# Reworked reduction and write-out of the later modulation rows (`mod_rows`), with a wider `ones` operand

A Trainium2 kernel in Tile, reviewed for correctness before it was run.

## The reference

~~~python
import math
import jax, jax.numpy as jnp
from jax import lax
import numpy as np
D_MODEL = 1024
BATCH = 1
SEQ = 512
DEPTH = 1
HEAD_DIM = 64
DIL_GROUPS = ((128, 1), (512, 4), (2048, 16))
N_DIL_GROUPS = 3
HEADS_PER_GROUP = 8
DIL_WIDTH = N_DIL_GROUPS * HEADS_PER_GROUP * HEAD_DIM
DIL_OUT = HEADS_PER_GROUP * HEAD_DIM
DIFF_HEADS = D_MODEL // (2 * HEAD_DIM)
DIFF_QK = DIFF_HEADS * 2 * HEAD_DIM
DIFF_V = DIFF_HEADS * 2 * HEAD_DIM
BLK = 128
NUM_BUCKETS = 32
MAX_DISTANCE = 2048
N_BIAS_HEADS = N_DIL_GROUPS * HEADS_PER_GROUP + DIFF_HEADS
IN_WIDTH = 3 * DIL_WIDTH + 2 * DIFF_QK + DIFF_V + 2 * D_MODEL
PEER_HEADS = 8
PEER_DQ = 256
PEER_DK = PEER_DQ // 2
N_KEYS = 128
N_EXPERTS = N_KEYS * N_KEYS
PEER_TOPK = 16
PEER_CHUNK = 128
NORM_EPS = 1e-6
SUBLN_EPS = 1e-5
NEG_INF = -1e30
kernel_name = 'hybrid_dilated_diff_peer_block'
def rmsnorm(x, g, eps=NORM_EPS):
    xf = x.astype(jnp.float32)
    y = xf * lax.rsqrt(jnp.mean(xf * xf, axis=-1, keepdims=True) + eps)
    return (y * g.astype(jnp.float32)).astype(x.dtype)
def t5_bucket(dist):
    max_exact = NUM_BUCKETS // 2
    d = jnp.maximum(dist, 0)
    ratio = jnp.log(jnp.maximum(d, 1).astype(jnp.float32) / max_exact) / math.log(MAX_DISTANCE / max_exact)
    large = jnp.minimum(max_exact + (ratio * (NUM_BUCKETS - max_exact)).astype(jnp.int32), NUM_BUCKETS - 1)
    return jnp.where(d < max_exact, d, large)
def dilated_group(q, k, v, bias_tab, n_back, r):
    b, s, h, dh = q.shape
    L = s // r
    Lp = -(-L // BLK) * BLK
    nb = Lp // BLK
    def strided(a):
        a = a.reshape(b, L, r, h, dh).transpose(0, 2, 1, 3, 4)
        a = jnp.pad(a, ((0, 0), (0, 0), (0, Lp - L), (0, 0), (0, 0)))
        return a.reshape(b, r, nb, BLK, h, dh)
    def with_prev(a):
        prev = jnp.pad(a, ((0, 0), (0, 0), (1, 0), (0, 0), (0, 0), (0, 0)))[:, :, :nb]
        return jnp.concatenate([prev, a], axis=3)
    qs, ks, vs = strided(q), strided(k), strided(v)
    kw, vw = with_prev(ks), with_prev(vs)
    qi = jnp.arange(BLK)[:, None]
    kj = jnp.arange(2 * BLK)[None, :]
    delta = qi + BLK - kj
    blk = jnp.arange(nb)[:, None, None]
    valid = (delta >= 0) & (delta <= n_back) & ((blk > 0) | (kj >= BLK))
    bias = bias_tab[t5_bucket(delta * r)].astype(jnp.float32).transpose(2, 0, 1)
    logits = jnp.einsum('bmnqhd,bmnkhd->bmnhqk', qs, kw).astype(jnp.float32) * (dh ** -0.5) + bias
    logits = jnp.where(valid[:, None], logits, NEG_INF)
    mx = jnp.max(logits, axis=-1, keepdims=True)
    p = jnp.exp(logits - mx)
    den = jnp.sum(p, axis=-1, keepdims=True)
    o = jnp.einsum('bmnhqk,bmnkhd->bmnqhd', p / den, vw.astype(jnp.float32))
    lse = (mx + jnp.log(den))[..., 0].transpose(0, 1, 2, 4, 3)
    def unstrided(a):
        a = a.reshape((b, r, Lp) + a.shape[4:])[:, :, :L]
        a = jnp.swapaxes(a, 1, 2)
        return a.reshape((b, s) + a.shape[3:])
    return unstrided(o), unstrided(lse)
def diff_attention(q, k, v, bias_tab, lam, subln_g, lam_init):
    b, s, h, _, dh = q.shape
    nb = s // BLK
    kpos = jnp.arange(s)
    qblocks = jnp.moveaxis(q.reshape(b, nb, BLK, h, 2, dh), 1, 0)
    vf = v.astype(jnp.float32)
    def one_block(args):
        qb, n = args
        qpos = n * BLK + jnp.arange(BLK)
        dist = qpos[:, None] - kpos[None, :]
        bias = bias_tab[t5_bucket(dist)].astype(jnp.float32).transpose(2, 0, 1)
        logits = jnp.einsum('bqhtd,bkhtd->bthqk', qb, k).astype(jnp.float32) * (dh ** -0.5) + bias
        logits = jnp.where(dist >= 0, logits, NEG_INF)
        att = jax.nn.softmax(logits, axis=-1)
        w = att[:, 0] - lam * att[:, 1]
        return jnp.einsum('bhqk,bkhd->bqhd', w, vf)
    o = lax.map(one_block, (qblocks, jnp.arange(nb)))
    o = jnp.moveaxis(o, 0, 1).reshape(b, s, h, 2 * dh)
    o = rmsnorm(o, subln_g, SUBLN_EPS) * (1.0 - lam_init)
    return o.reshape(b, s, h * 2 * dh).astype(q.dtype)
def token_mixer(h, w_in, w_pa, w_pb, w_o, lq1, lk1, lq2, lk2, subln_g, rel_bias, lam_init):
    b, s, _ = h.shape
    proj = h @ w_in
    sizes = [DIL_WIDTH, DIL_WIDTH, DIL_WIDTH, DIFF_QK, DIFF_QK, DIFF_V, D_MODEL]
    cuts = [int(i) for i in np.cumsum(sizes)]
    qa, ka, va, qb, kb, vb, ga, gb = jnp.split(proj, cuts, axis=-1)
    shp_a = (b, s, N_DIL_GROUPS, HEADS_PER_GROUP, HEAD_DIM)
    qa, ka, va = qa.reshape(shp_a), ka.reshape(shp_a), va.reshape(shp_a)
    outs, lses = [], []
    for g, (window, dil) in enumerate(DIL_GROUPS):
        tab = rel_bias[:, g * HEADS_PER_GROUP:(g + 1) * HEADS_PER_GROUP]
        o, lse = dilated_group(qa[:, :, g], ka[:, :, g], va[:, :, g], tab, window // dil, dil)
        outs.append(o)
        lses.append(lse)
    wts = jax.nn.softmax(jnp.stack(lses, 0), axis=0)
    oa = jnp.sum(wts[..., None] * jnp.stack(outs, 0), axis=0).reshape(b, s, DIL_OUT).astype(h.dtype)
    lam = jnp.exp(jnp.sum(lq1 * lk1)) - jnp.exp(jnp.sum(lq2 * lk2)) + lam_init
    ob = diff_attention(qb.reshape(b, s, DIFF_HEADS, 2, HEAD_DIM), kb.reshape(b, s, DIFF_HEADS, 2, HEAD_DIM),
                        vb.reshape(b, s, DIFF_HEADS, 2 * HEAD_DIM), rel_bias[:, N_DIL_GROUPS * HEADS_PER_GROUP:],
                        lam, subln_g, lam_init)
    merged = jax.nn.sigmoid(ga) * (oa @ w_pa) + jax.nn.sigmoid(gb) * (ob @ w_pb)
    return merged @ w_o
def peer(h, w_q, sub_keys, u_tab, v_tab):
    b, s, d = h.shape
    t = b * s
    xt = h.reshape(t, d)
    q = (xt @ w_q).reshape(t, PEER_HEADS, 2, PEER_DK)
    sc = jnp.einsum('thpd,pkd->thpk', q, sub_keys).astype(jnp.float32)
    top_s, top_i = lax.top_k(sc, PEER_TOPK)
    cand_s = (top_s[:, :, 0, :, None] + top_s[:, :, 1, None, :]).reshape(t, PEER_HEADS, PEER_TOPK * PEER_TOPK)
    cand_id = (top_i[:, :, 0, :, None] * N_KEYS + top_i[:, :, 1, None, :]).reshape(t, PEER_HEADS, PEER_TOPK * PEER_TOPK)
    best_s, best_j = lax.top_k(cand_s, PEER_TOPK)
    ids = jnp.take_along_axis(cand_id, best_j, axis=-1)
    gates = jax.nn.softmax(best_s, axis=-1)
    nc = t // PEER_CHUNK
    def chunk(args):
        xc, idc, gc = args
        u = u_tab[idc]
        act = jax.nn.gelu(jnp.einsum('cd,chkd->chk', xc, u).astype(jnp.float32))
        vv = v_tab[idc]
        return jnp.einsum('chk,chkd->cd', (gc * act).astype(xc.dtype), vv)
    out = lax.map(chunk, (xt.reshape(nc, PEER_CHUNK, d),
                          ids.reshape(nc, PEER_CHUNK, PEER_HEADS, PEER_TOPK),
                          gates.reshape(nc, PEER_CHUNK, PEER_HEADS, PEER_TOPK)))
    return out.reshape(b, s, d)
def setup_inputs(seed: int = 0) -> dict:
    key = jax.random.key(seed)
    ks = jax.random.split(key, 21)
    f32 = jnp.float32
    def nrm(k, shape, std):
        return jax.random.normal(k, shape, f32) * std
    x = nrm(ks[0], (BATCH, SEQ, D_MODEL), 1.0)
    c = nrm(ks[1], (BATCH, D_MODEL), 1.0)
    w_ada = nrm(ks[2], (DEPTH, D_MODEL, 6 * D_MODEL), 0.5 * D_MODEL ** -0.5)
    b_ada = nrm(ks[3], (DEPTH, 6 * D_MODEL), 0.02)
    norm1_g = 1.0 + nrm(ks[4], (DEPTH, D_MODEL), 0.02)
    norm2_g = 1.0 + nrm(ks[5], (DEPTH, D_MODEL), 0.02)
    w_in = nrm(ks[6], (DEPTH, D_MODEL, IN_WIDTH), D_MODEL ** -0.5)
    w_proj_a = nrm(ks[7], (DEPTH, DIL_OUT, D_MODEL), DIL_OUT ** -0.5)
    w_proj_b = nrm(ks[8], (DEPTH, DIFF_V, D_MODEL), DIFF_V ** -0.5)
    w_out = nrm(ks[9], (DEPTH, D_MODEL, D_MODEL), D_MODEL ** -0.5)
    lam_q1 = nrm(ks[10], (DEPTH, HEAD_DIM), 0.1)
    lam_k1 = nrm(ks[11], (DEPTH, HEAD_DIM), 0.1)
    lam_q2 = nrm(ks[12], (DEPTH, HEAD_DIM), 0.1)
    lam_k2 = nrm(ks[13], (DEPTH, HEAD_DIM), 0.1)
    subln_g = 1.0 + nrm(ks[14], (DEPTH, 2 * HEAD_DIM), 0.02)
    rel_bias = nrm(ks[15], (NUM_BUCKETS, N_BIAS_HEADS), 0.5)
    peer_wq = nrm(ks[16], (DEPTH, D_MODEL, PEER_HEADS * PEER_DQ), D_MODEL ** -0.5)
    peer_subkeys = nrm(ks[17], (DEPTH, 2, N_KEYS, PEER_DK), PEER_DK ** -0.5)
    peer_u = nrm(ks[18], (DEPTH, N_EXPERTS, D_MODEL), D_MODEL ** -0.5)
    peer_v = nrm(ks[19], (DEPTH, N_EXPERTS, D_MODEL), PEER_HEADS ** -0.5)
    final_g = 1.0 + nrm(ks[20], (D_MODEL,), 0.02)
    return {'x': x, 'c': c, 'w_ada': w_ada, 'b_ada': b_ada, 'norm1_g': norm1_g, 'norm2_g': norm2_g,
            'w_in': w_in, 'w_proj_a': w_proj_a, 'w_proj_b': w_proj_b, 'w_out': w_out,
            'lam_q1': lam_q1, 'lam_k1': lam_k1, 'lam_q2': lam_q2, 'lam_k2': lam_k2, 'subln_g': subln_g,
            'rel_bias': rel_bias, 'peer_wq': peer_wq, 'peer_subkeys': peer_subkeys,
            'peer_u': peer_u, 'peer_v': peer_v, 'final_g': final_g}
def reference(x, c, w_ada, b_ada, norm1_g, norm2_g, w_in, w_proj_a, w_proj_b, w_out,
              lam_q1, lam_k1, lam_q2, lam_k2, subln_g, rel_bias, peer_wq, peer_subkeys,
              peer_u, peer_v, final_g):
    cond = jax.nn.silu(c)
    for l in range(DEPTH):
        lam_init = 0.8 - 0.6 * math.exp(-0.3 * l)
        mod = (cond @ w_ada[l] + b_ada[l])[:, None, :]
        sh1, sc1, g1, sh2, sc2, g2 = jnp.split(mod, 6, axis=-1)
        h = rmsnorm(x, norm1_g[l]) * (1.0 + sc1) + sh1
        x = x + g1 * token_mixer(h, w_in[l], w_proj_a[l], w_proj_b[l], w_out[l],
                                 lam_q1[l], lam_k1[l], lam_q2[l], lam_k2[l], subln_g[l], rel_bias, lam_init)
        h = rmsnorm(x, norm2_g[l]) * (1.0 + sc2) + sh2
        x = x + g2 * peer(h, peer_wq[l], peer_subkeys[l], peer_u[l], peer_v[l])
    return rmsnorm(x, final_g)
_drawn_inputs = setup_inputs
def setup_inputs(seed=0):
    import zlib
    import numpy as np
    out = dict(_drawn_inputs(seed))
    spreads = {}
    factors = {'b_ada': 3.475,
     'norm1_g': 8.0,
     'norm2_g': 23.494,
     'lam_q1': 200.0,
     'lam_q2': 41.864,
     'lam_k2': 22.992,
     'subln_g': 24.827,
     'final_g': 23.102}
    for name, (base, spread) in spreads.items():
        noise = np.random.default_rng([zlib.crc32(name.encode()), seed]).standard_normal(out[name].shape)
        drawn = base * np.exp(spread * noise) if base else spread * noise
        out[name] = __import__('jax').numpy.asarray(drawn.astype(out[name].dtype))
    for name, factor in factors.items():
        out[name] = (out[name] * factor).astype(out[name].dtype)
    return out
~~~

## The kernel before

This version passed the check below.

Parts that the change does not touch are left out, as marked.

~~~python
import math
from contextlib import ExitStack
import numpy as np
import concourse.bass as bass
import concourse.tile as tile
from concourse import mybir
from concourse.masks import make_identity
from concourse._compat import with_exitstack
F32 = mybir.dt.float32
F32R = mybir.dt.float32r
BF16 = mybir.dt.bfloat16
I32 = mybir.dt.int32
U32 = mybir.dt.uint32
AF = mybir.ActivationFunctionType
ALU = mybir.AluOpType
AX = mybir.AxisListType
PSUM = bass.MemoryType.PSUM
DRAM = bass.MemoryType.DRAM
P = 128
D = 1024
T = 512
KD = D // P
NT = T // P
DH = 64
NB = 32
NEG = -1e30
LAM_INIT = 0.8 - 0.6 * math.exp(-0.0)
LEN_A, LEN_D = 383, 639
OFF_B, OFF_C, OFF_D = LEN_A, LEN_A + LEN_D, LEN_A + 2 * LEN_D
LEN_ALL = LEN_A + 3 * LEN_D
N_TILES = 128
HW = 256
RATE = {"w": 2, "a": 0.75, "b": 2, "o1": 1.5, "q1": 1.25, "q0": 0, "r0": 0.5, "o0": 0, "pt": 2, "G": 0.45, "pG": 0.4,
        "c": 0.76}
EARLY = 8
RS = 1
FN = 0
XA = 4
TL = 1
AH = 2
AJ = 1
GT = 1
OT = 1
NPE = 56
H0 = 5
PRI = 1000
PECH = (2, 6)
MRATE = 0.7
MSTART = 10
O3 = 2
LOOK = 1
# ... lines 52 to 72 left out
def block(ctx, tc, x, cT, w_ada, bT, b_row, g1T, norm2_g, w_in, w_pa, w_pb, w_out, lq1, lk1, lq2, lk2,
          sublnT, rel_bias, w_q, skT, u_tab, uT, v_tab, final_g, sel, flip, out):
    nc = tc.nc
    sb = ctx.enter_context(tc.tile_pool(name="sb", bufs=1))
    dr = ctx.enter_context(tc.tile_pool(name="dr", bufs=1, space=DRAM))
    wp = ctx.enter_context(tc.tile_pool(name="wp", bufs=1))
    fr_guard = tc.tile_pool(name="fr", bufs=1)
    fr = fr_guard.__enter__()
    ps_guard = tc.tile_pool(name="ps", bufs=1, space=PSUM)
    pools = {"ps": ps_guard.__enter__()}
    def bank(nm, bufs):
        return lambda: pools["ps"].tile([P, 512], F32, name=nm, tag=nm, bufs=pools.get(nm, bufs))
    mm_ps, tp_ps, sc_ps, o_ps = bank("mm", 3), bank("tp", 2), bank("sc", 2), bank("ops", 1)
    def unit(nm, tag, bufs, dt=F32):
        return fr.tile([P, 1024], dt, name=nm, tag=tag, bufs=bufs)
    def shared(nm):
        return wp.tile([P, D], F32, name=nm, tag="wraw", bufs=7)
    ring_n = [0, 0, 0, 0]
    def place_of(kind, nm, dt=F32):
        if kind == 0:
            return wp.tile([P, 1024], dt, name=nm, tag="wraw", bufs=7)
        tag = ("", "whi", "wlo")[kind]
        ring_n[kind] += 1
        if ring_n[kind] % 3 == 0:
            return unit(nm, tag + "3", 1, dt)
        return wp.tile([P, 1024], dt, name=nm, tag=tag, bufs=2)
    def front_place(i):
        if i < 5:
            return shared("wa")
        if i < 11:
            return place_of(1 + (i + 1) % 2, "wa")
        if i < 13:
            return unit("wa", f"oa{i - 11}", 1)
        if i < 15:
            return fr.tile([P, 1280], F32, name="wa", tag="band", bufs=2)[:, 0:1024]
        return fr.tile([P, 1536], F32, name="wa", tag="tk")[:, 0:1024]
    def half2(nm):
        return fr.tile([P, 1280], F32, name=nm, tag="L", bufs=2)
    def half(nm, tag="h_k", bufs=2):
        return fr.tile([P, T], F32, name=nm, tag=tag, bufs=bufs)
    def vr(nm, dt=F32):
        return unit(nm, "v", 5, dt)
    def rows_of(src, nm, make, off=0):
        r = make(nm)
        nc.sync.dma_start(r, bass.AP(tensor=src.tensor, offset=src.offset + off, ap=[[0, P], [1, D]]))
        return r
    def rsqrt(v, n, nm):
        y = sb.tile([P, n], F32, name=f"rs_y_{nm}", tag=f"rsy{n}", bufs=2)
        t = sb.tile([P, n], F32, name=f"rs_t_{nm}", tag=f"rst{n}", bufs=2)
        i = sb.tile([P, n], I32, name=f"rs_i_{nm}", tag=f"rsi{n}", bufs=2)
        nc.vector.tensor_scalar(i, v.bitcast(I32), 1, None, op0=ALU.arith_shift_right)
        nc.vector.tensor_scalar(y.bitcast(I32), i, -1.0, float(0x5F3759DF), op0=ALU.mult, op1=ALU.add)
        if n == 1 and RS:
            h = sb.tile([P, 1], F32, name=f"rs_h_{nm}", tag="rsh", bufs=2)
            nc.vector.tensor_scalar(h, v, -0.5, None, op0=ALU.mult)
            for _ in range(3):
                nc.vector.tensor_scalar(t, y, y, h, op0=ALU.mult, op1=ALU.mult)
                nc.vector.tensor_scalar(y, t, 1.5, y, op0=ALU.add, op1=ALU.mult)
            return y
        for _ in range(3):
            nc.vector.tensor_mul(t, y, y)
            nc.vector.scalar_tensor_tensor(t, t, -0.5, v, op0=ALU.mult, op1=ALU.mult)
            nc.vector.scalar_tensor_tensor(y, t, 1.5, y, op0=ALU.add, op1=ALU.mult)
        return y
    ident = sb.tile([P, P], F32, name="ident")
    make_identity(nc, ident)
    ones = fr.tile([P, 1], F32, name="ones")
    nc.vector.memset(ones, 1.0)
    c_sb = fr.tile([P, KD], F32, name="c_sb")
    with tc.high_priority():
        nc.sync.dma_start(c_sb, cT)
    xrow = {}
    def load_x(b):
        for n in range(2 * b, 2 * b + 2):
            xrow[n] = vr(f"x{n}")
            nc.sync.dma_start(xrow[n], x[n * P:(n + 1) * P, :])
    with tc.high_priority():
        b_sb = fr.tile([P, 16], F32, name="b_sb")
        nc.sync.dma_start(b_sb, bT[:, 0:16])
        g1_sb = fr.tile([P, KD], F32, name="g1_sb")
        nc.sync.dma_start(g1_sb, g1T)
        sg_sb = fr.tile([P, 1], F32, name="sg_sb")
        nc.sync.dma_start(sg_sb, sublnT)
    cs = fr.tile([P, KD], F32, name="cs")
    nc.scalar.activation(cs, c_sb, AF.Tanh, scale=0.5)
    nc.vector.scalar_tensor_tensor(cs, cs, 1.0, c_sb, op0=ALU.add, op1=ALU.mult)
    nc.vector.tensor_scalar(cs, cs, 0.5, None, op0=ALU.mult)
    def load_ada(chunk, kh, unit):
        wa = unit.rearrange("p (k n) -> p k n", k=4)
        nc.sync.dma_start(wa, w_ada[512 * kh:512 * kh + 512, chunk * 256:(chunk + 1) * 256]
                          .rearrange("(k p) n -> p k n", p=P))
        return wa
    def mod_partial(kh, acc, wa):
        for k in range(4):
            c = cs[:, 4 * kh + k:4 * kh + k + 1]
            if kh == k == 0:
                nc.vector.tensor_scalar(acc, wa[:, 0, :], c, None, op0=ALU.mult)
            else:
                nc.vector.scalar_tensor_tensor(acc, wa[:, k, :], c, acc, op0=ALU.mult, op1=ALU.add)
    modc = fr.tile([P, 16], F32, name="modc")
    s1 = fr.tile([P, KD], F32, name="s1")
    with tc.high_priority():
        ada = []
        for i in range(16):
            if i == XA:
                load_x(0)
            ada.append(load_ada(i // 4 + 4 * (i // 2 % 2), i % 2, front_place(i)))
    def first_modulation(i):
        pm = mm_ps()
        for u, ch in enumerate((i, 4 + i)):
            at = 4 * i + 2 * u
            if 2 * i + u in PECH:
                for j in range(2):
                    for k in range(KD):
                        nc.tensor.matmul(pm[:, 2 * u + j:2 * u + j + 1], ada[at + k // 4][:, k % 4, j * P:(j + 1) * P],
                                         cs[:, k:k + 1], start=(k == 0), stop=(k == KD - 1))
                continue
            acc = fr.tile([P, 256], F32, name="wacc", tag="rep", bufs=4)
            for kh in range(2):
                mod_partial(kh, acc, ada[at + kh])
            for j in range(2):
                nc.tensor.matmul(pm[:, 2 * u + j:2 * u + j + 1], acc[:, j * P:(j + 1) * P], ones[:, 0:1],
                                 start=True, stop=True)
        c2 = slice(2 * i, 2 * i + 2)
        nc.vector.tensor_add(modc[:, c2], pm[:, 0:2], b_sb[:, c2])
        nc.vector.scalar_tensor_tensor(s1[:, c2], pm[:, 2:4], 1.0, b_sb[:, 8 + 2 * i:10 + 2 * i], op0=ALU.add, op1=ALU.add)
        nc.vector.tensor_mul(s1[:, c2], s1[:, c2], g1_sb[:, c2])
    mod_dr = dr.tile([4, D], F32, name="mod_dr")
    def mod_rows(sec, t):
        for hf in range(2):
            sl = slice(512 * hf, 512 * hf + 512)
            br, ng = half("mbr")[0:1, :], half("mng")[0:1, :]
            nc.sync.dma_start(br, b_row[sec * D + 512 * hf:sec * D + 512 * hf + 512].rearrange("(a n) -> a n", a=1))
            if sec == 4:
                nc.sync.dma_start(ng, norm2_g[sl].rearrange("(a n) -> a n", a=1))
            pm = mm_ps()
            nc.tensor.matmul(pm[0:1, :], ones[:, 0:1], t[:, sl], start=True, stop=True)
            nc.vector.tensor_add(br, pm[0:1, :], br)
            if sec == 4:
                nc.vector.scalar_tensor_tensor(br, br, 1.0, ng, op0=ALU.add, op1=ALU.mult)
            nc.sync.dma_start(mod_dr[sec - 2:sec - 1, sl], br)
    def later_modulation():
        for sec in range(2, 6):
            t = fr.tile([P, 1536], F32, name="wacc", tag="tk")[:, 0:D]
            for q4 in range(4):
                for kh in range(2):
                    mod_partial(kh, t[:, 256 * q4:256 * q4 + 256], load_ada(4 * sec + q4, kh, shared("wa")))
                    yield
            mod_rows(sec, t)
    def mod_row(sec, make):
        return rows_of(mod_dr, f"mod{sec}", make, (sec - 2) * D)
    def first_norm(b):
        ss = fr.tile([P, 2], F32, name="ss1", tag="ss1", bufs=2)
        for n in range(2):
            junk = half2("junk")[:, 0:D]
            nc.scalar.activation(junk, xrow[2 * b + n], AF.Square, accum_out=ss[:, n:n + 1])
        nc.vector.tensor_scalar(ss, ss, 1.0 / D, 1e-6, op0=ALU.mult, op1=ALU.add)
        rs1 = rsqrt(ss, 2, "n1")
        for n in range(2):
            nc.vector.tensor_scalar(xrow[2 * b + n], xrow[2 * b + n], rs1[:, n:n + 1], None, op0=ALU.mult)
    def half_T(b, nm):
        t = wp.tile([P, 2, KD, HW], F32R, name=nm, tag=f"h{b}")
        return [t[:, i] for i in range(2)]
    h_in = [half_T(b, f"h{b}") for b in range(2)]
    def split(hi, lo, src, eng=None):
        nc.scalar.copy(hi, src)
        (eng or nc.vector).tensor_sub(lo, src, hi.bitcast(F32))
    low = [nc.vector, nc.gpsimd]
    wkey = ["w"]
    low_n = [0]
    def low_engine():
        low_n[0] += 1
        return low[low_n[0] % len(low)]
    def first_h(b, k2):
        pt = (tp_ps, sc_ps)[k2 // 2 % 2]()
        for i in range(4):
            nc.tensor.transpose(pt[:, i * P:(i + 1) * P],
                                xrow[2 * b + i % 2][:, (k2 + i // 2) * P:(k2 + i // 2 + 1) * P], ident)
        h = half("h_k")
        for k in range(k2, k2 + 2):
            at = slice(HW * (k - k2), HW * (k - k2) + HW)
            nc.scalar.activation(h_in[b][0][:, k, :], pt[:, at], AF.Identity, bias=modc[:, k:k + 1], scale=s1[:, k:k + 1])
            nc.vector.tensor_scalar(h[:, at], pt[:, at], s1[:, k:k + 1], modc[:, k:k + 1], op0=ALU.mult, op1=ALU.add)
            low_engine().tensor_sub(h_in[b][1][:, k, :], h[:, at], h_in[b][0][:, k, :].bitcast(F32))
    with tc.high_priority():
        for i in range(4):
# ... lines 259 to 264 left out
    def pump(k):
        if not running:
            return
        n = credit.get(k, 0) + (RATE[k] if k else 1 << 20)
        while n >= 1 and running:
            try:
# ... lines 271 to 275 left out
    mod_left, mod_credit = [later_modulation()], [-MSTART * MRATE]
    def load_unit(src, nm):
        a = src.shape[1]
        raw = place_of(0, f"w_{nm}")
        nc.sync.dma_start(raw.rearrange("p (a b) -> p a b", a=a), src)
        hi, lo = place_of(1, f"wh_{nm}", F32R), place_of(2, f"wl_{nm}", F32R)
        split(hi, lo, raw, low_engine())
# ... lines 283 to 289 left out
        return [t.rearrange("p (a b) -> p a b", a=a) for t in (hi, lo)]
    def cols(src, kt, c0, nm):
        v = src[:, c0:c0 + P].rearrange("(k p) n -> p k n", p=P)
        if kt == KD:
            w = load_unit(v, nm)
            return lambda i, k: w[i][:, k, :]
        raw = half(f"w_{nm}", "qT", 2)
        nc.sync.dma_start(raw.rearrange("p (a b) -> p a b", a=kt), v)
        hi, lo = place_of(1, f"wh_{nm}", F32R)[:, :512], place_of(2, f"wl_{nm}", F32R)[:, :512]
        split(hi, lo, raw)
        w = [t.rearrange("p (a b) -> p a b", a=kt) for t in (hi, lo)]
        return lambda i, k: w[i][:, k, :]
    def cols256(src, kt, c0, nm):
        us = [load_unit(src[512 * u:512 * u + 512, c0:c0 + 256].rearrange("(k p) n -> p k n", p=P), nm)
              for u in range(kt // 4)]
        return lambda i, k: us[k // 4][i][:, k % 4, :]
    def mm3(out_ps, a, b, kt, last=0):
        order = [(k, 0, j) for k in range(kt) for j in (0, 1)] + [(k, 1, 0) for k in range(kt)]
        for n, (k, i, j) in enumerate(order):
            if last:
                i, j = j, i
            r = nc.tensor.matmul(out_ps, a(i, k), b(j, k), start=(n == 0), stop=(n == 3 * kt - 1))
        return r
    def tok(parts, sl=slice(0, HW)):
        return lambda i, k: parts[i][:, k, sl]
    rb = fr.tile([P, NB], F32, name="rb")
    nc.vector.memset(rb, 0.0)
    nc.sync.dma_start(rb[0:NB], rel_bias)
    nc.vector.memset(rb[NB:NB + 1], 1.0)
    flip_sb = fr.tile([P, P], F32, name="flip_sb")
    nc.sync.dma_start(flip_sb, flip)
    vec_dr = dr.tile([8, LEN_ALL], F32, name="vec_dr")
    def bias_vectors(part):
        sel_sb = fr.tile([P, 2, D], F32, name="sel_sb", tag="ob0").rearrange("p a b -> p (a b)")
        vec = fr.tile([8, 1536], F32, name="vec", tag="ob1")
        at = 0
        for hg, o, ln in part:
            nc.sync.dma_start(sel_sb[:, at:at + ln], sel[:, o:o + ln])
            pb = mm_ps()
            nc.tensor.matmul(pb[0:8, 0:ln], rb[:, 8 * hg:8 * hg + 8], sel_sb[:, at:at + ln], start=True, stop=True)
            nc.vector.tensor_copy(vec[:, at:at + ln], pb[0:8, 0:ln])
            nc.sync.dma_start(vec_dr[:, o:o + ln], vec[:, at:at + ln])
            at += ln
    def bias_band(t, h, at, o, m, w):
        nc.sync.dma_start(t[:, at:at + m * w].rearrange("p (m w) -> p m w", m=m),
                          bass.AP(tensor=vec_dr.tensor, offset=vec_dr.offset + h * LEN_ALL + o,
                                  ap=[[1, P], [LEN_D, m], [1, w]]))
    lv = half("lv").rearrange("p (a b) -> p a b", b=P)[:, :, 0:DH]
    for i, a in enumerate((lq1, lk1, lq2, lk2)):
        nc.sync.dma_start(lv[:, i, :], bass.AP(tensor=a.tensor, offset=a.offset, ap=[[0, P], [1, DH]]))
    lsum = fr.tile([P, 2], F32, name="lsum")
    lj = fr.tile([P, DH], F32, name="lj")
# ... lines 342 to 344 left out
    lexp = fr.tile([P, 2], F32, name="lexp")
    nc.scalar.activation(lexp, lsum, AF.Exp)
    nlam = fr.tile([P, 1], F32, name="nlam")
    nc.vector.tensor_sub(nlam, lexp[:, 1:2], lexp[:, 0:1])
    nc.vector.tensor_scalar(nlam, nlam, LAM_INIT, None, op0=ALU.subtract)
    sg8 = fr.tile([P, 1], F32, name="sg8")
    nc.vector.tensor_scalar(sg8, sg_sb, 1.0 - LAM_INIT, None, op0=ALU.mult)
    qzt = []
    for i in range(5):
        t = fr.tile([P, 2, HW], F32, name=f"qz{i}", tag="qz", bufs=5)
# ... lines 355 to 361 left out
    k_dr = dr.tile([20, P, HW], F32, name="k_dr")
    v_dr = dr.tile([10, P, 2, HW], F32, name="v_dr")
    def query(hin, c0, q, nm):
        wq = cols(w_in, KD, c0, nm)
        p = mm_ps()[:, 0:HW]
        mm3(p, wq, tok(hin), KD)
        for s in range(2):
            r = slice(64 * s, 64 * s + 64)
            nc.scalar.activation(q[r, s].rearrange("p (n t) -> p n t", n=2),
                                 p[r].rearrange("p (n t) -> p n t", n=2)[:, :, ::-1], AF.Copy, scale=DH ** -0.5)
    def key(b, hin, c0, k, i):
        wk = cols(w_in, KD, c0, "k")
        p = mm_ps()[:, 0:HW]
        mm3(p, wk, tok(hin), KD)
        nc.scalar.copy(k[:, b * HW:(b + 1) * HW], p)
        if b == 0:
            nc.sync.dma_start(k_dr[i], k[:, 0:HW])
        else:
            nc.sync.dma_start(k[:, 0:HW], k_dr[i])
    last_mm = [None]
    def values(b, hin, c0, i):
# ... lines 383 to 386 left out
        for n in range(2):
            p = mm_ps()
            last_mm[0] = mm3(p[:, :HW], tok(hin, slice(n * P, (n + 1) * P)), wv, KD, 1)
            nc.scalar.copy(v[:, 2 * b + n, :], p[:, :HW])
        if b == 0:
            nc.sync.dma_start(v_dr[i], v[:, 0:2, :])
        return v
    def dilated_pair(b, hp, k3, q, vs, dst):
        po = o_ps()[:, 0:2 * P].rearrange("p (n s d) -> p n s d", n=2, s=2)
        den = fr.tile([P, 2, 2], F32, name="den", tag="den", bufs=2)
        for s in range(2):
            h = 2 * hp + s
            bw = T if b else HW
            band = fr.tile([P, 1280], F32, name="band", tag="band", bufs=2)
            bias_band(band, h, 0, 0, 1, 256)
            bias_band(band, h, 256, OFF_B + T - bw, 2, bw)
            for n in (0, 1):
# ... lines 404 to 409 left out
                L = half2("L")
                st = fr.tile([P, 4], F32, name="st", tag="st", bufs=4)
                groups = [[0, 1, 2]] if gn == 0 else [[0, 1], [2]] if gn == 1 else [[0], [1], [2]]
                for i, gs in enumerate(groups):
                    pS = sc_ps()
                    o = at[gs[0]]
                    e = at[gs[-1]] + w[gs[-1]]
                    for g in gs:
                        nc.tensor.matmul(pS[:, at[g] - o:at[g] - o + w[g]], q[g][:, s, n * P:(n + 1) * P],
                                         k3[g][:, first[g] * P:(gn + 1) * P], start=True, stop=True)
                    if gn == 0:
                        bias = band[:, 0:768].rearrange("p (g w) -> p g w", g=3)[:, :, P:2 * P]
                        src = pS[:, 0:e].rearrange("p (g w) -> p g w", g=3)
                        to = L[:, 0:e].rearrange("p (g w) -> p g w", g=3)
                    else:
                        bias, src, to = band[:, bo[gs[0]]:bo[gs[0]] + e - o], pS[:, 0:e - o], L[:, o:e]
                    nc.vector.tensor_tensor_reduce(to, src, bias, 1.0, -3e38, ALU.add, ALU.max, st[:, i:i + 1])
                m = len(groups)
                if m > 1:
# ... lines 429 to 432 left out
                for b0 in range(0, len(blocks), 4):
                    part = blocks[b0:b0 + 4]
                    pT = tp_ps()
                    for i in range(len(part)):
                        nc.tensor.transpose(pT[:, i * P:(i + 1) * P], L[:, (b0 + i) * P:(b0 + i + 1) * P], ident)
                    PT = half("PT", "PT", 3)
                    nc.scalar.copy(PT[:, :len(part) * P], pT[:, :len(part) * P])
                    for i, (g, kb) in enumerate(part):
                        c = P * (hp % 2) + 64 * s
                        nc.tensor.matmul(po[:, n, s, :], PT[:, i * P:(i + 1) * P], vs[g][:, kb, c:c + 64],
                                         start=(b0 + i == 0), stop=(b0 + i == len(blocks) - 1), skip_group_check=True)
                pump("a")
        nc.vector.reciprocal(den, den)
        o = half("oR")[:, 0:2 * P]
        ov = o.rearrange("p (n s d) -> p n s d", n=2, s=2)
        nc.vector.tensor_tensor(ov, po, den[:, :, :, None].to_broadcast([P, 2, 2, DH]), ALU.mult)
        pT = tp_ps()
        for n in range(2):
            nc.tensor.transpose(pT[:, n * P:(n + 1) * P], o[:, n * P:(n + 1) * P], flip_sb)
        nc.scalar.copy(dst[0], pT[:, 0:HW])
        nc.vector.tensor_sub(dst[1], pT[:, 0:HW], dst[0].bitcast(F32))
    def diff_block(n, q, kk, bd, vb, po, at):
        w = (n + 1) * P
        st = fr.tile([P, 2, 4], F32, name="dst", tag="dst", bufs=4)
        LL = half2("Ld")[:, 0:2 * w].rearrange("p (t w) -> p t w", t=2)
        for t in range(2):
            pS = sc_ps()
            nc.tensor.matmul(pS[:, :w], q[:, t, :], kk[:, :w], start=True, stop=True)
            nc.vector.tensor_tensor_reduce(LL[:, t, :], pS[:, :w], bd, 1.0, -3e38, ALU.add, ALU.max, st[:, 0, t:t + 1])
        nc.vector.tensor_scalar(st[:, 0, 2:4], st[:, 0, 0:2], -1.0, None, op0=ALU.mult)
        for t in range(2):
# ... lines 464 to 466 left out
        nc.scalar.activation(LL[:, 1, :], LL[:, 1, :], AF.Copy, scale=st[:, 1, 3:4])
        nc.vector.scalar_tensor_tensor(LL[:, 0, :], LL[:, 0, :], st[:, 1, 2:3], LL[:, 1, :], op0=ALU.mult, op1=ALU.add)
        pT = tp_ps()
        for kb in range(n + 1):
            nc.tensor.transpose(pT[:, kb * P:(kb + 1) * P], LL[:, 0, kb * P:(kb + 1) * P], ident)
        PT = half("PT", "PT", 3)
        nc.scalar.copy(PT[:, :w], pT[:, :w])
        for kb in range(n + 1):
            nc.tensor.matmul(po[:, at:at + P], PT[:, kb * P:(kb + 1) * P], vb(kb),
                             start=(kb == 0), stop=(kb == n), skip_group_check=True)
    def diff_finish(ob, dst, h0):
        rows = ob.rearrange("p h (n b) -> p (h n) b", n=2)
        obss = fr.tile([P, 4], F32, name="obss", tag="obss", bufs=2)
        for i in range(4):
            sq = half("sq", "PT", 3)[:, 0:P]
            nc.scalar.activation(sq, rows[:, i, :], AF.Square, accum_out=obss[:, i:i + 1])
        nc.vector.tensor_scalar(obss, obss, 1.0 / P, 1e-5, op0=ALU.mult, op1=ALU.add)
        rso = rsqrt(obss, 4, "ob")
        for i in range(4):
            nc.scalar.activation(rows[:, i, :], rows[:, i, :], AF.Copy, scale=rso[:, i:i + 1])
        pT = tp_ps()
        for i in range(4):
            nc.tensor.transpose(pT[:, i * P:(i + 1) * P], rows[:, i, :], flip_sb)
        t = half("obT", "PT", 3) if OT else half("obT")
        nc.scalar.activation(t, pT, AF.Copy, scale=sg8)
        split(*[d[:, h0:h0 + 2, :].rearrange("p h t -> p (h t)") for d in dst], t, low_engine())
# ... lines 493 to 496 left out
    def mixer(b, between):
        hin = h_in[b]
        oa = [fr.tile([P, 4, HW], F32R, name=f"oa{b}{i}", tag=f"oa{i}") for i in range(2)]
        for hp in range(4):
            if hp % 2 == 0:
                vs = []
                for g in range(3):
                    vs.append(values(b, hin, 3072 + 512 * g + P * hp, 2 * g + hp // 2))
                    if b == hp == 0:
                        with tc.issue_after(last_mm[0].ins):
                            early[g]()
            k3, q = [half("k3", "k", 5) for g in range(3)], [next_qz() for g in range(3)]
            for g in range(3):
                query(hin, 512 * g + P * hp, q[g], "q")
# ... lines 511 to 513 left out
        for h in range(8):
            if h % 2 == 0:
                v = values(b, hin, 6656 + P * h, 6 + h // 2)
            kk = half("kd", "k", 5)
            q = next_qz()
            query(hin, 4608 + P * h, q, "qb")
            key(b, hin, 5632 + P * h, kk, 12 + h)
            bw = T if b else HW
            bd = fr.tile([P, 1280], F32, name="bd", tag="band", bufs=2)[:, 0:bw]
            bias_band(bd, h, 0, OFF_D + T - bw, 1, bw)
# ... lines 524 to 529 left out
            if h == 0:
                between(4)
                ob = [fr.tile([P, KD, HW], F32R, name=f"ob{b}{i}", tag=f"ob{i}") for i in range(2)]
# ... lines 533 to 538 left out
    x1_dr = dr.tile([T, D], F32, name="x1_dr")
    h2_dr = dr.tile([2 * P, D], F32, name="h2_dr")
    sk_sb = fr.tile([P, 2, P], F32, name="sk_sb")
    nc.sync.dma_start(sk_sb, skT.rearrange("a d k -> d a k"))
    iota = sb.tile([P, P], F32, name="iota")
    nc.gpsimd.iota(iota, pattern=[[1, P]], base=0, channel_multiplier=0, allow_small_or_imprecise_dtypes=True)
    TS, TI, BEST, BJ = {}, {}, {}, {}
    scratch = {"rep": lambda: fr.tile([P, 256], F32, name="rep", tag="rep", bufs=4),
               "cand": lambda: half2("cand"),
               "tk": lambda: half2("tkt")[:, 0:D],
               "oh": lambda: fr.tile([P, 2048], BF16, name="oh", tag="band", bufs=2),
               "ti": lambda: fr.tile([P, 256], BF16, name="ti", tag="ti", bufs=2),
               "gden": lambda: fr.tile([P, 8], F32, name="gden", tag="gden", bufs=2)}
    def begin_topk(n, t):
# ... lines 553 to 555 left out
        BJ[n] = t[:, 640:768].bitcast(U32).rearrange("p (h k) -> p h k", h=8)
    def top16(src, vals, idx):
        rep = scratch["rep"]()[:, :src.shape[-1]]
        nc.vector.max(vals[:, 0:8], src)
        nc.vector.max_index(idx[:, 0:8], vals[:, 0:8], src)
        nc.vector.match_replace(rep, vals[:, 0:8], src, -3e38)
        nc.vector.max(vals[:, 8:16], rep)
        nc.vector.max_index(idx[:, 8:16], vals[:, 8:16], rep)
    NC_ = 80
    HG = 4
    NS = HG * 16
    def choose(n, h0, nh, out):
        ns = 16 * nh
        cand = scratch["cand"]()[:, 0:nh * NC_].rearrange("p (h c) -> p h c", h=nh)
        hs = slice(h0, h0 + nh)
        tv = TS[n].rearrange("p (h two) k -> p h two k", two=2)[:, hs]
        best, bj = BEST[n][:, hs], BJ[n][:, hs]
        nc.vector.tensor_tensor(cand[:, :, 0:16], tv[:, :, 0, 0:1].to_broadcast([P, nh, 16]), tv[:, :, 1, :], ALU.add)
        for h in range(nh):
            nc.vector.tensor_tensor(cand[:, h, 16:72].rearrange("p (a b) -> p a b", a=7),
                                    tv[:, h, 0, 1:8][:, :, None].to_broadcast([P, 7, 8]),
                                    tv[:, h, 1, 0:8][:, None, :].to_broadcast([P, 7, 8]), ALU.add)
        nc.vector.tensor_tensor(cand[:, :, 72:80], tv[:, :, 0, 8:16], tv[:, :, 1, 0:1].to_broadcast([P, nh, 8]), ALU.add)
        for h in range(nh):
            top16(cand[:, h, :], best[:, h, :], bj[:, h, :])
# ... lines 581 to 593 left out
        nc.vector.scalar_tensor_tensor(rj, af, 9.0, bf, op0=ALU.is_ge, op1=ALU.mult)
        nc.vector.tensor_scalar(ri, af, -1.0, 0.0, op0=ALU.add, op1=ALU.max)
        nc.vector.tensor_add(ri, ri, rj)
        nc.vector.tensor_sub(rj, bf, rj)
# ... lines 598 to 610 left out
    def choose_gates(n, h0, nh, out):
# ... lines 612 to 615 left out
        nc.scalar.activation(gate, gate, AF.Exp)
        nc.vector.tensor_reduce(den, gate, AX.X, ALU.add)
        nc.vector.reciprocal(den, den)
        nc.vector.tensor_tensor(gate, gate, den[:, :, None].to_broadcast([P, nh, 16]), ALU.mult)
    def scores(n, h, qts, held=None):
        pS = sc_ps()
        for b in range(2):
            for p2 in range(2):
                o = P * (2 * b + p2)
                nc.tensor.matmul(pS[:, o:o + P], qts[p2][:, b * P:(b + 1) * P], sk_sb[:, p2, :], start=True, stop=True)
        sc = half("sc", "k", 5)
        if held is None:
            nc.scalar.copy(sc, pS)
        else:
            nc.scalar.copy(sc[:, 0:HW], pS[:, 0:HW])
            nc.scalar.copy(held[:, h, :], pS[:, HW:T])
        for b in range(2 if held is None else 1):
            best_keys(n + b, h, sc[:, HW * b:HW * b + HW])
    def best_keys(n, h, sc):
# ... lines 635 to 639 left out
    def last_norm(n, acc):
# ... lines 641 to 645 left out
        t = grow()
        for hf in range(2):
            sl = slice(512 * hf, 512 * hf + 512)
            nc.vector.tensor_mul(t[:, sl], rows[0][:, sl], acc[hf])
            nc.vector.tensor_add(x1[:, sl], x1[:, sl], t[:, sl])
        ssf = sb.tile([P, 1], F32, name="ssf", tag="ssf", bufs=2)
        nc.scalar.activation(t, x1, AF.Square, accum_out=ssf)
        nc.vector.tensor_scalar(ssf, ssf, 1.0 / D, 1e-6, op0=ALU.mult, op1=ALU.add)
        r = rsqrt(ssf, 1, f"f{n}")
        nc.vector.scalar_tensor_tensor(x1, x1, r, rows[1], op0=ALU.mult, op1=ALU.mult)
        nc.sync.dma_start(out[n * P:(n + 1) * P, :], x1)
    def last_norms(ns, accs):
# ... lines 658 to 661 left out
        for i, n in enumerate(ns):
            t = grow()
            s = sb.tile([P, 2], F32, name="ssl", tag="ssl", bufs=2)
            for hf in range(2):
                sl = slice(512 * hf, 512 * hf + 512)
                with tc.issue_after(last[0]) if last else ExitStack():
                    nc.vector.tensor_mul(t[:, sl], rows[0][:, sl], accs[i][hf])
                last[:] = [nc.vector.tensor_add(xs[i][:, sl], xs[i][:, sl], t[:, sl]).ins]
                nc.scalar.activation(t[:, sl], xs[i][:, sl], AF.Square, accum_out=s[:, hf:hf + 1])
                if i == 0 or hf:
                    nc.gpsimd.tensor_tensor(xs[i][:, sl], xs[i][:, sl], rows[1][:, sl], ALU.mult)
            ss.append(s)
        for i, n in enumerate(ns):
            s = ss[i]
            nc.vector.tensor_scalar(s[:, 0:1], s[:, 0:1], s[:, 1:2], 1.0 / D, op0=ALU.add, op1=ALU.mult)
            nc.vector.tensor_scalar(s[:, 0:1], s[:, 0:1], 1e-6, None, op0=ALU.add)
            r = rsqrt(s[:, 0:1], 1, f"f{n}")
            for hf in range(2):
                sl = slice(512 * hf, 512 * hf + 512)
                if hf:
                    nc.scalar.activation(xs[i][:, sl], xs[i][:, sl], AF.Copy, scale=r)
                elif i:
                    nc.vector.scalar_tensor_tensor(xs[i][:, sl], xs[i][:, sl], r, rows[1][:, sl], op0=ALU.mult, op1=ALU.mult)
                else:
                    nc.vector.tensor_scalar(xs[i][:, sl], xs[i][:, sl], r, None, op0=ALU.mult)
                (nc.sync, nc.scalar)[hf].dma_start(out[n * P:(n + 1) * P, sl], xs[i][:, sl])
    def gather(tab, ids, s):
        r = grow()
        nc.gpsimd.indirect_dma_start(out=r, out_offset=None, in_=tab,
                                     in_offset=bass.IndirectOffsetOnAxis(ap=ids[:, s:s + 1], axis=0))
        return r
    def ahead(order):
# ... lines 694 to 700 left out
    def by_rows(ids, gates, h2_row, make):
        order = [(0, n, s) for n in range(2) for s in range(P)] + \
                [(1, n, s) for n in range(2) for s in range(0 if n else NPE, P)]
        rows = ahead([(v_tab if v else u_tab, ids[n], s) for v, n, s in order])
        acc = {}
        for v, n, s in order:
            r = next(rows)
            if v == 0 and s == 0:
                h2 = h2_row(n)
                act[n] = sb.tile([P, P], F32, name=f"act{n}")
# ... lines 711 to 756 left out
    def tail(b, oa, ob, finish, after):
# ... lines 758 to 797 left out
        xs = fr.tile([P, 2, D], F32, name=f"x1{b}", tag="ob0")
# ... lines 799 to 801 left out
        m2T = fr.tile([P, 2, KD], F32, name="m2T", tag="m2T")
# ... lines 803 to 805 left out
        ssq = fr.tile([P, 2, 4], F32, name="ssq", tag="ssq", bufs=2)
        for c in range(4):
            w = cols256(w_out, KD, 256 * c, "o")
            cs_ = slice(256 * c, 256 * c + 256)
            for n in range(2):
                p = mm_ps()[:, 0:256]
                mm3(p, lambda i, k: mp[k][:, i, n * P:(n + 1) * P], w, KD, 1)
                t = fr.tile([P, 256], F32, name="ot", tag="rep", bufs=4)
                nc.vector.tensor_mul(t, p, g1row[:, cs_])
                nc.vector.tensor_add(xs[:, n, cs_], xs[:, n, cs_], t)
                junk = fr.tile([P, 256], F32, name="junk", tag="rep", bufs=4)
# ... lines 817 to 820 left out
        for n in range(2):
            ss2 = fr.tile([P, 1], F32, name="ss2", tag="ss2", bufs=2)
# ... lines 823 to 825 left out
            diag2.append(fr.tile([P, 256], F32, name="diag2", tag="rep", bufs=4)[:, 0:P])
# ... lines 827 to 851 left out
        tk = fr.tile([P, 2, 768], F32, name="tk", tag="tk")
        for n in range(2):
            begin_topk(2 * b + n, tk[:, n, :])
        held = None if b else fr.tile([P, KD, HW], F32, name="held", tag="ob1")
# ... lines 856 to 871 left out
    ids = [sb.tile([P, P], I32, name=f"ids{n}") for n in range(2)]
    gates = [sb.tile([P, P], F32, name=f"gate{n}") for n in range(2)]
    def h2_row(n):
        r = sb.tile([P, D], F32, name=f"h2_{n}", tag="ga", bufs=1)
        nc.sync.dma_start(r, h2_dr[n * P:(n + 1) * P, :])
        return r
    def make_acc(n):
        if n == 0:
            return sb.tile([P, D], F32, name="acc_rows", tag="ga", bufs=1)
        return ga.tile([P, D], F32, name="ga2", tag="ga")
    def late_psum():
        nonlocal ga
        ps_guard.__exit__(None, None, None)
        ga = ctx.enter_context(tc.tile_pool(name="gp", bufs=1, space=PSUM))
        pe_acc.append(ga.tile([P, D], F32, name="ga1", tag="ga"))
        late_guard.append(tc.tile_pool(name="ps2", bufs=1, space=PSUM))
# ... lines 888 to 897 left out
    def keys(n, h0, nh):
        ns = 16 * nh
        sl = slice(16 * h0, 16 * h0 + ns)
        f = fr.tile([P, 256], F32, name="idf", tag="rep", bufs=4)
# ... lines 902 to 909 left out
    idT = sb.tile([P, 3, 256], F32, name="idT")
# ... lines 911 to 926 left out
    def big(nm, tag, bufs, dt=F32):
        return wp.tile([P, 1024], dt, name=nm, tag="w" + tag, bufs=bufs)
    more, turn_e = [], [0]
    def expert_unit(src, a):
        pump("c")
        raw = shared("eraw")
# ... lines 933 to 941 left out
    def activations(ep, dst):
        S = s_ps()
        for j in range(2):
            U = expert_unit(uT[2 * ep + j], KD)
            mm3(S[:, 256 * j:256 * j + 256], lambda i, k: U[i][:, k, :], lambda i, k: h2d[i][:, k, :], KD)
        nc.scalar.activation(dst, S, AF.Gelu_apprx_tanh)
    G0 = wp.tile([P, 2 * EARLY, 256], F32, name="G0", tag="h0")
# ... lines 949 to 959 left out
    pe = ctx.enter_context(tc.tile_pool(name="pe", bufs=1))
    pg_guard = tc.tile_pool(name="pg", bufs=1, space=PSUM)
    pg = pg_guard.__enter__()
    def g_ps():
        return pg.tile([P, 512], F32, name="g_ps", tag="g", bufs=3)
    def s_ps():
        return pp.tile([P, 512], F32, name="s_ps", tag="s", bufs=2)
    G1 = pe.tile([P, P - 2 * EARLY, 256], F32, name="G1")
# ... lines 968 to 971 left out
    def s_part(ep):
        wg = pe.tile([P, 512], F32, name="wg", tag="wg", bufs=2)
# ... lines 974 to 976 left out
    def v_part(ep, wg):
        w = [pe.tile([P, 512], F32R, name=f"w{i}", tag=f"w{i}", bufs=1) for i in range(2)]
        split(w[0], w[1], wg)
        for j in range(2):
            e = 2 * ep + j
            V = expert_unit(v_tab[e * P:(e + 1) * P, :], 2)
# ... lines 983 to 988 left out
    iota_ps = pg.tile([P, 512], F32, name="iota_ps")[:, 0:P]
# ... lines 990 to 1014 left out
    pp = ctx.enter_context(tc.tile_pool(name="pp", bufs=1, space=PSUM))
    acc = [[pp.tile([P, 512], F32, name=f"acc{b}{hf}") for hf in range(2)] for b in range(2)]
    low[:] = [nc.vector, nc.vector, nc.gpsimd]
    w = s_part(0)
    for ep in range(N_TILES // 2):
        nxt = s_part(ep + 1) if ep + 1 < N_TILES // 2 else None
        v_part(ep, w)
        if ep == EARLY - 1:
            more.append(wp.tile([P, 4, 1024], F32R, name="more", tag="h0"))
# ... lines 1024 to 1030 left out
def kernel(**inputs):
# ... lines 1032 to 1052 left out
    for name, a in given.items():
        a = _np.ascontiguousarray(a)
        arrays[f"in_{name}_dram"] = a
        args.append(nc.dram_tensor(f"in_{name}_dram", a.shape, _mybir.dt.from_np(a.dtype), kind="ExternalInput").ap())
    args.append(nc.dram_tensor("out_0_dram", (T, D), F32, kind="ExternalOutput").ap())
# ... lines 1058 to 1062 left out
~~~

## The change

`mod_rows` must sum a [128, 1024] partial product over partitions, add the bias (and, for section 4, form `(1 + scale) * norm2_g`), and store one row of `mod_dr`. The old form worked on a single partition in two halves. The new form sends each 256-column quarter to its own 32-partition quadrant of one PSUM bank, using a 32-column `ones`. One vector add then covers the whole row, and a single DMA writes partitions 0, 32, 64 and 96 back. Fewer PSUM tiles, shorter vector instructions and fewer DMAs should take load off the front phase.

~~~diff
--- before.py
+++ after.py
@@ -135,9 +135,9 @@
             nc.vector.scalar_tensor_tensor(y, t, 1.5, y, op0=ALU.add, op1=ALU.mult)
         return y
     ident = sb.tile([P, P], F32, name="ident")
     make_identity(nc, ident)
-    ones = fr.tile([P, 1], F32, name="ones")
+    ones = fr.tile([P, 32], F32, name="ones")
     nc.vector.memset(ones, 1.0)
     c_sb = fr.tile([P, KD], F32, name="c_sb")
     with tc.high_priority():
         nc.sync.dma_start(c_sb, cT)
@@ -198,20 +198,22 @@
         nc.vector.scalar_tensor_tensor(s1[:, c2], pm[:, 2:4], 1.0, b_sb[:, 8 + 2 * i:10 + 2 * i], op0=ALU.add, op1=ALU.add)
         nc.vector.tensor_mul(s1[:, c2], s1[:, c2], g1_sb[:, c2])
     mod_dr = dr.tile([4, D], F32, name="mod_dr")
     def mod_rows(sec, t):
-        for hf in range(2):
-            sl = slice(512 * hf, 512 * hf + 512)
-            br, ng = half("mbr")[0:1, :], half("mng")[0:1, :]
-            nc.sync.dma_start(br, b_row[sec * D + 512 * hf:sec * D + 512 * hf + 512].rearrange("(a n) -> a n", a=1))
-            if sec == 4:
-                nc.sync.dma_start(ng, norm2_g[sl].rearrange("(a n) -> a n", a=1))
-            pm = mm_ps()
-            nc.tensor.matmul(pm[0:1, :], ones[:, 0:1], t[:, sl], start=True, stop=True)
-            nc.vector.tensor_add(br, pm[0:1, :], br)
-            if sec == 4:
-                nc.vector.scalar_tensor_tensor(br, br, 1.0, ng, op0=ALU.add, op1=ALU.mult)
-            nc.sync.dma_start(mod_dr[sec - 2:sec - 1, sl], br)
+        def quarters(src, off, nm):
+            r = half(nm)[:, 0:256]
+            nc.sync.dma_start(r, bass.AP(tensor=src.tensor, offset=src.offset + off, ap=[[256, 4], [0, 32], [1, 256]]))
+            return r
+        br = quarters(b_row, sec * D, "mbr")
+        ng = quarters(norm2_g, 0, "mng") if sec == 4 else None
+        pm = mm_ps()[:, 0:256]
+        for q in range(4):
+            nc.tensor.matmul(pm[32 * q:32 * q + 32, :], ones, t[:, 256 * q:256 * q + 256], start=True, stop=True,
+                             skip_group_check=True)
+        nc.vector.tensor_add(br, pm, br)
+        if sec == 4:
+            nc.vector.scalar_tensor_tensor(br, br, 1.0, ng, op0=ALU.add, op1=ALU.mult)
+        nc.sync.dma_start(mod_dr[sec - 2:sec - 1, :].rearrange("a (q n) -> (a q) n", q=4), br[0:P:32, :])
     def later_modulation():
         for sec in range(2, 6):
             t = fr.tile([P, 1536], F32, name="wacc", tag="tk")[:, 0:D]
             for q4 in range(4):
~~~

## The check

The check is the build for the chip, then a run in the instruction-level simulator with its race detector on. The run must end, and the outputs must be finite and agree with the reference within bounds. The ways it can end:

A. it passes
B. a data race: two accesses to the same memory (SBUF, PSUM or DRAM) that nothing orders, a PSUM bank conflict among them
C. a semaphore race: a wait that different increments can meet, or an increment or clear that is not ordered with a wait and can change what the wait sees
D. deadlock or hang: instructions wait on each other for ever, whether the build finds the cycle, the simulator stops, or the run times out
E. NaN or inf turns up in an output or on the way
F. wrong values: finite, but they differ from the reference by more than the check allows
G. a read of memory that was never written or still holds another tile's data, or an access out of bounds
H. the build refuses the kernel: no space, an operand or instruction that the hardware rules do not allow, or a check of the builder such as low-precision accumulation
I. the chip stops the program with an error

## The review, before the run

**PSUM.** `pm = mm_ps()[:, 0:256]` uses 1 KiB of one 2 KiB bank. Matmul `q` writes `pm[32 * q:32 * q + 32, :]` with K=128, M=32, N=256. All four use `start=True` in the same bank. The Trainium skill, "PSUM — Partial Sum Buffer", puts the cleared zone of a starting matmul at the bank times the quadrants it writes. The four groups sit in four quadrants, and each is one matmul, so none can clear another's sum. Together they write all 128 partitions and 256 columns, so `nc.vector.tensor_add(br, pm, br)` reads no unwritten element. Tile orders that add after the four matmuls, and only PE and DVE touch the bank.

**Column position.** No visible matmul in the earlier version writes PSUM at a non-zero start partition, so this path is new to the kernel. No tile position is passed, so it has to come from the operands. The Trainium skill, "TensorE: Matmul & The Clock Gate", allows output starts of 0/32/64/96 and says the output slice picks the column tile. With M=32 every slice is exactly one quadrant. Both operands are plain F32, not F32R. Start 96 could only fail through a stricter builder rule, and no text available here states one.

**Load DMA.** The source is `ap=[[256, 4], [0, 32], [1, 256]]`, 4·32·256 = 32768 elements. The destination `r` is [128, 256], also 32768. In flat order partition 32q+j receives quarter q, as needed. The ranks differ, while the other visible DMAs match shapes. A strict shape check would refuse it. A lowering that split the SBUF side into partition steps in a second dimension would mis-address. `b_row` and `norm2_g` were 1-D before, so offsets `sec * D` and 0 are in bounds. The source repeats elements; the destination names each once.

**Store DMA.** `br[0:P:32, :]` steps partitions in dim 0 only and has shape [4, 256]. `"a (q n) -> (a q) n"` of a [1, 1024] row is also [4, 256] with strides 256 and 1. Quarter q lands at columns 256q, matching `mod_row`.

**Slots.** `mbr` and `mng` share tag `h_k` with two buffers. Section 4 needs two at once, as before; other sections need one. Only one `mm` tile per section is used instead of two. No new slot wait appears. `t` is read by four matmuls rather than two, and its `tk` slot is released after all of them.

**Values.** Each of the 32 rows in a quadrant is the same ones-weighted sum over 128 partitions. Bias is added quarter for quarter, and section 4 applies `(br + 1.0) * ng` on the same layout. The arithmetic matches the old row. `first_modulation` still uses `ones[:, 0:1]`, and the memset fills all 32 columns.

**DRAM order.** `mod_dr` is still written once per section row and read through `rows_of`. The store covers the whole row, so the dependency is no weaker than with two half-row stores.

**SBUF space.** `ones` grows from 4 to 128 bytes per partition, which is 32 to 128 after padding to 32 bytes. Adding up visible tags gives about 122880 bytes for `fr`, 77824 for `wp` and 12032 for `sb`, in total about 212736. The Trainium skill, "SBUF — State Buffer", leaves 224 − 16, about 208 KiB. Visible slack is therefore very small, and the change takes 96 bytes. Tiles in the omitted lines could use the rest, so this cannot be closed from the text shown.

**Least trusted place.** The builder's acceptance deserves the least trust: the matmul at partition 96 without an explicit position, the rank-mismatched load, and the 96 extra bytes in a nearly full SBUF. Data flow and ordering are closed.

A 0.60, B 0.02, C 0.01, D 0.02, E 0.01, F 0.04, G 0.02, H 0.27, I 0.01

Forecast: A

## The result

The version passed the check. It also gave the right result on a Trainium2 chip.

## Which parts matter

Each of these was run through the same check:

- the change without its part at lines 139 to 139 (from `ones = fr.tile([P, 1], F32, name="ones")`) of the kernel before: was refused by the build ("AssertionError: matmul output partition dimension mismatch: expected 1 (lhsT free dimension), but got 32 /   line 305, in cols256: us = [load_unit(src[512 * u:512 * u + 512, c0:c0 + 256].rearrange("(k p) n -> p k n", p=P), nm) /   line 290, in load_unit: if next(mod_left[0], 0) == 0:")
- the change without its part at lines 202 to 213 (from `for hf in range(2):`) of the kernel before: passed the check

## Why

The check passed, and the output on a Trainium2 chip was right. The points below say what carries that result.

**Matmul shape.** `nc.tensor.matmul(pm[32 * q:32 * q + 32, :], ones, t[:, 256 * q:256 * q + 256], ...)` needs the output partition count to equal the free size of `ones`. That is why `ones` became `[P, 32]`. With `ones` left at one column, the build refused: "matmul output partition dimension mismatch: expected 1 (lhsT free dimension), but got 32". The two edits therefore go together in one direction only. The widened `ones` with the old `mod_rows` passed, since the old code slices `ones[:, 0:1]`.

**Four starting groups in one bank.** Each `q` uses `start=True`, so each clears written-bits over the bank on the quadrants it writes. Outputs start at 0, 32, 64 and 96 and are 32 partitions tall, so each group owns one quadrant. Each is also a single matmul, so no partial sum waits for a later one. A slip that made a group two accumulating matmuls, and interleaved it with another group in the same quadrant, would lose a partial sum (not run). Whether `skip_group_check=True` is needed here is not run.

**Full write before the add.** `nc.vector.tensor_add(br, pm, br)` reads all 128 partitions and 256 columns. The four matmuls write exactly that region, and Tile orders the add after them. Keeping one-row outputs at the four quadrant starts would leave 124 partitions unwritten under the same full-height add (not run).

**Loads.** `ap=[[256, 4], [0, 32], [1, 256]]` gives 4 · 32 · 256 = 32768 elements, equal to `[128, 256]`. In flat order partition 32q + j receives quarter q. The pass shows that the builder accepts a three-dimensional source for a two-dimensional tile. It also supports the values in rows 0, 32, 64 and 96, which alone are stored. The other 124 rows reach no output, so their values are not compared with the reference.

**Store.** `br[0:P:32, :]` steps partitions in dim 0 and is `[4, 256]`. The rearranged row of `mod_dr` is `[4, 256]` with strides 256 and 1. Quarter q lands at column 256q, where `rows_of` expects it.

**Slots.** `mbr` and `mng` still share tag `h_k` with two buffers, and section 4 still needs two at once. `half` allocates 512 columns as before, so slicing to 256 changes no slot size. The `tk` tile `t` is now released after four matmuls instead of two.

**Space.** `ones` grows from 4 to 128 bytes per partition. The run that kept only this growth passed, so it fits.

The evidence does not settle whether the change is faster. It also does not show how much SBUF is left.

## On a chip

A simulator pass alone leaves open whether the silicon clears and sets written-bits per 32-partition quadrant as assumed; a skill page gives the quadrant rule as measured, and since each group here is a single matmul and clearing touches bits and not data, no sum depends on it. A PSUM bank conflict is among the faults the check itself looks for. For this version the chip run gave the right result, but the number of runs is not shown.

## The review in hindsight

The forecast was right. The step that decided it was: "The four groups sit in four quadrants, and each is one matmul, so none can clear another's sum." Together with the count of 128 partitions by 256 columns written before the add, it closed the main route to wrong values and to unwritten reads.

The largest doubt, 0.27 on H, rested on three open items. The 96 extra bytes were settled by the run that kept only the wider `ones`, which passed. The matmul at partition 96 and the rank-mismatched load were settled by the full pass. The text shown gave no builder rule on the rank-mismatched load, so leaving it open was fair.

One thing was left implicit: the review gave each matmul as M=32 into a 32-partition slice, which is the right match, but did not name the equality of output partitions and free size of `ones` as a builder condition. That condition is the one rule the runs show being enforced, and comparing `ones = fr.tile([P, 32], ...)` with `pm[32 * q:32 * q + 32, :]` closes it by reading.

The review also did not say that, since `br[0:P:32, :]` stores only rows 0, 32, 64 and 96, the other rows' values have no effect on the output.

## What to carry to other kernels

When a matmul output is made taller, compare its partition count with the free size of the stationary operand; the build refuses a mismatch. When several starting matmuls share a PSUM bank, check that none starts on a 32-partition quadrant where another group is still accumulating, and that together they write every element that a later full-height read touches. When one shared constant is widened for a new use, check that older users slice it, and that the extra bytes fit.
